# A change to a kernel

A Trainium2 kernel in raw Bass. Each change is traced through the code before it is run; then its result is given, and at the end why.

## The inputs

From the reference program:

~~~python
D_MODEL = 1024
BATCH = 1
SEQ = 128
DEPTH = 2
DEC_BATCH = 1
DEC_SEQ = 256
PAST_LEN = 128
GRID_W = 64
D_CONV = D_MODEL // 4
D_HYENA = D_MODEL // 4
D_ATTN = D_MODEL - D_CONV - D_HYENA
DIFF_DK = 64
N_HEADS = D_ATTN // (2 * DIFF_DK)
DIFF_DV = 2 * DIFF_DK
IN_COLS = 2 * D_CONV + 3 * D_HYENA + 3 * D_ATTN
CONV_WIDTH = 31
SHORT_WIDTH = 3
HYENA_ORDER = 2
HYENA_EMB = 17
HYENA_BANDS = (HYENA_EMB - 1) // 2
HYENA_HIDDEN = 64
HYENA_MIN_DECAY = math.log(1e-2) / 1.5
HYENA_MAX_DECAY = math.log(1e-2) / 0.3
N_EXPERTS = 64
TOP_K = 8
N_GROUPS = 8
TOPK_GROUPS = 4
GROUP_SCORE_TOP = 2
D_EXPERT = 256
D_SHARED = 256
ROUTED_SCALE = 2.5
EXPERT_BLOCK = 128
Q_BLOCK = 128
ROPE_BASE = 10000.0
EPS = 1e-6
N_MOD = 6
kernel_name = 'diff_hymba_flow_step'
~~~

The reference program's inputs, by name, type and shape:

~~~text
x_prompt: float32 [1, 128, 1024]
x_sample: float32 [1, 256, 1024]
cache_k: float32 [1, 2, 4, 128, 128]
cache_v: float32 [1, 2, 4, 128, 128]
c: float32 [1, 1024]
c_ctx: float32 [1024]
w_mod: float32 [2, 1024, 6144]
b_mod: float32 [2, 6144]
g_pre_mix: float32 [2, 1024]
g_post_mix: float32 [2, 1024]
g_pre_ffn: float32 [2, 1024]
g_post_ffn: float32 [2, 1024]
w_in: float32 [2, 1024, 2816]
w_out: float32 [2, 1024, 1024]
conv_w: float32 [2, 31, 256]
conv_b: float32 [2, 256]
conv_ln_g: float32 [2, 256]
conv_ln_b: float32 [2, 256]
hy_short_w: float32 [2, 3, 768]
hy_short_b: float32 [2, 768]
hy_w1: float32 [2, 17, 64]
hy_b1: float32 [2, 64]
hy_w2: float32 [2, 64, 64]
hy_b2: float32 [2, 64]
hy_freq: float32 [2, 64]
hy_w3: float32 [2, 64, 1024]
hy_bias: float32 [2, 2, 256]
lam_q1: float32 [2, 64]
lam_k1: float32 [2, 64]
lam_q2: float32 [2, 64]
lam_k2: float32 [2, 64]
subln_g: float32 [2, 128]
router_w: float32 [2, 1024, 64]
router_b: float32 [2, 64]
exp_w_gate: float32 [2, 64, 1024, 256]
exp_w_up: float32 [2, 64, 1024, 256]
exp_w_down: float32 [2, 64, 256, 1024]
sh_w_gate: float32 [2, 1024, 256]
sh_w_up: float32 [2, 1024, 256]
sh_w_down: float32 [2, 256, 1024]
~~~

## The kernel

This version passes the check below. Parts that the changes do not touch are left out, as marked.

~~~python
import math
from contextlib import ExitStack
import concourse.bass as bass
from concourse import mybir
F32 = mybir.dt.float32
F32R = mybir.dt.float32r
ALU = mybir.AluOpType
ACT = mybir.ActivationFunctionType
AX = mybir.AxisListType.X
P = 128
DM = 1024
KD = DM // P
DEPTH = 2
NT = 3
# ... lines 15 to 33 left out
NU = NPAIR + NFULL
# ... lines 35 to 58 left out
class Own:
    def __init__(self, eng):
        self.eng, self.n = eng, {}
    def sig(self, ins, sem):
        ins.then_inc(sem, 1)
        self.n[id(sem)] = self.n.get(id(sem), 0) + 1
    def wait(self, sem, back=0):
        if self.n.get(id(sem), 0) - back > 0:
            self.eng.wait_ge(sem, self.n[id(sem)] - back)
    def do(self, ins, sem):
        self.sig(ins, sem)
        self.wait(sem)
def build(nc, I, O):
    lam_init = [0.8 - 0.6 * math.exp(-0.3 * l) for l in range(DEPTH)]
    with ExitStack() as ctx:
        def sb(name, shape, dt=F32, c=ctx):
            return c.enter_context(nc.sbuf_tensor(name, shape, dt))
        X = sb("X", [P, NT, DM])
        with ExitStack() as ht:
            HT = sb("HT", [P, KD, TOK], c=ht)
        YH = sb("YH", [P, DM], F32R)
        YL = sb("YL", [P, DM], F32R)
        SCAT = sb("SCAT", [P, 2, TOK], F32R)
        sb("unused", [P, KD * TOK - 2 * DM - 2 * TOK])
# ... lines 83 to 85 left out
        with ExitStack() as o_GROWH:
            GROWH = sb("GROWH", [P, 2, DM], F32R, c=o_GROWH)
        GROW = sb("GROW", [P, 2, DM])
# ... lines 89 to 93 left out
        MODR = sb("MODR", [P, 6, KD, 2])
        ASC = sb("ASC", [P, 2, KD, 2])
        GC = sb("GC", [P, 2, KD, 2])
        ST = sb("ST", [P, 64])
        HALF = sb("HALF", [P, 6])
        with ExitStack() as o_SCRH:
            SCRH = sb("SCRH", [P, DM], F32R, c=o_SCRH)
        SCR = sb("SCR", [P, 1088])
        RSM = sb("RSM", [P, 176])
        NRD = sb("NRD", [P, DEPTH], mybir.dt.int32)
        h_rows = nc.dram_tensor("h_rows", [TOK, DM], F32, kind="Internal").ap()
# ... lines 105 to 121 left out
        with ExitStack() as me:
            with ExitStack() as hs:
                HTOK = sb("HTOK", [P, NT, DM], c=hs)
            YH1 = sb("YH1", [P, DM], F32R, c=me)
            YL1 = sb("YL1", [P, DM], F32R, c=me)
            sb("unused1", [P, (NT - 2) * DM], c=me)
            ACTV = sb("ACTV", [P, DE], c=me)[:, :]
            SGM = sb("SGM", [P, DE], c=me)[:, :]
            XG = sb("XG", [P, 2, DM], c=me)
# ... lines 131 to 152 left out
        RS3 = SCR[:, 0:192].rearrange("p (t e) -> p t e", t=NT)
        SEL = SCR[:, 192:384].rearrange("p (t e) -> p t e", t=NT)
        MAX8 = SCR[:, 384:576].rearrange("p (t g e) -> p t g e", t=NT, g=8)
        CM1 = SCR[:, 576:768].rearrange("p (t i j) -> p t i j", t=NT, i=8)
        CM2 = SCR[:, 768:960].rearrange("p (t i j) -> p t i j", t=NT, i=8)
        MSK = SCR[:, 384:576].rearrange("p (t e) -> p t e", t=NT)
        SELM = SCR[:, 768:960].rearrange("p (t e) -> p t e", t=NT)
        KEYR = SCR[:, 960:1024]
        CMPR = SCR[:, 1024:1088]
# ... lines 162 to 169 left out
        PSB = ctx.enter_context(nc.psum_tensor("PSB", [P, 8 * 512], F32))
        PS = [PSB[:, i * 512:(i + 1) * 512] for i in range(8)]
# ... lines 172 to 186 left out
        FRS = ST[0:64, 40:43]
# ... lines 188 to 191 left out
        MROWS = (GROW[:, 0, :],) + (CO[:, :, :].rearrange("p a b -> p (a b)")[:, 0:DM],) * 3
# ... lines 193 to 201 left out
        XN = (YT[:, :, :].rearrange("p a b -> p (a b)").rearrange("p (t d) -> p t d", t=NT),
              FLT[:, 0:NT * DM].rearrange("p (t d) -> p t d", t=NT))
# ... lines 204 to 210 left out
        YB = ((6, 0, 2), (0, 2, 4))
# ... lines 212 to 233 left out
        def sem(name):
            if name not in sems:
                sems[name] = ctx.enter_context(nc.semaphore(name))
            return sems[name]
        const_in, x_in, par_in, ctx_in, kv_out, y_out = map(
            sem, ("const_in", "x_in", "par_in", "ctx_in", "kv_out", "y_out"))
        chunk_in = [sem(f"chunk_in{i}") for i in range(SLOTS + 1)]
        gu_in = [sem(f"gu_in{b}") for b in range(NBUF)]
        dn_in = [sem(f"dn_in{b}") for b in range(NBUF)]
        rows_in = [sem(f"rows_in{b}") for b in range(2)]
        (h_out, sh_gu, sh_sig, sh_a1, sh_act, sh_at, sh_ah, sh_dn, pe_cnt, pe_sw, pe_perm, a_stk, d_sel, d_sw, d_perm, d_ord,
         d_sort, d_nrd, d_oh, pe_list, d_lst, p_scat, pe_rows, e_low, e_high, pe_gu, a_sig, d_a1, d_act, pe_at, a_at, pe_dn,
         a_yh, d_yl, pe_sc) = map(sem, (
             "h_out", "sh_gu", "sh_sig", "sh_a1", "sh_act", "sh_at", "sh_ah", "sh_dn", "pe_cnt", "pe_sw", "pe_perm", "a_stk",
             "d_sel", "d_sw", "d_perm", "d_ord", "d_sort", "d_nrd", "d_oh", "pe_list", "d_lst", "p_scat", "pe_rows", "e_low",
             "e_high", "pe_gu", "a_sig", "d_a1", "d_act", "pe_at", "a_at", "pe_dn", "a_yh", "d_yl", "pe_sc"))
        class More:
            def __init__(self):
                (self.shift, self.sel, self.onehot, self.lists, self.lst, self.rows_in, self.rows, self.e, self.w_in, self.gu,
                 self.sig, self.a1, self.act, self.at, self.a, self.dn, self.yh, self.yl, self.scat, self.sc) = [
                     sem(f"more_{n}") for n in (
                         "shift", "sel", "onehot", "lists", "lst", "rows_in", "rows", "e", "w_in", "gu", "sig", "a1", "act",
                         "at", "a", "dn", "yh", "yl", "scat", "sc")]
        m = More()
        def turns(eng, l):
            rounds = eng.value_load(NRD[0:1, l:l + 1], min_val=0, max_val=NT)
            if l == 0:
                return rounds, 0
            return rounds, eng.value_load(NRD[0:1, 0:1], min_val=0, max_val=NT)
        (pe_hid, pe_filt, pe_spec, mod_used, mod_half, pe_mod, pe_grow, pe_hT, pe_u, pe_ztr, pe_zspec, pe_conv, pe_ln, pe_qk,
         pe_S, pe_PT, pe_O, pe_OT, pe_y, pe_rt, pe_tk) = map(sem, (
             "pe_hid", "pe_filt", "pe_spec", "mod_used", "mod_half", "pe_mod", "pe_grow", "pe_hT", "pe_u", "pe_ztr", "pe_zspec",
             "pe_conv", "pe_ln", "pe_qk", "pe_S", "pe_PT", "pe_O", "pe_OT", "pe_y", "pe_rt", "pe_tk"))
        (a_hid, a_mod, a_spec, a_cond, a_lam, a_grow, a_ss, a_hT, a_u, a_zt, a_ln, a_qk, a_exp, a_PT, a_oss, a_OT,
         a_yss, a_rt, a_tk, a_col, a_ms, a_yms) = map(sem, (
             "a_hid", "a_mod", "a_spec", "a_cond", "a_lam", "a_grow", "a_ss", "a_hT", "a_u", "a_zt", "a_ln", "a_qk",
             "a_exp", "a_PT", "a_oss", "a_OT", "a_yss", "a_rt", "a_tk", "a_col", "a_ms", "a_yms"))
        (d_cond, d_fr, d_arg, d_filt, d_mod, d_xn, d_hT, d_u, d_cv, d_sc, d_rope, d_ln, d_zs, d_gate,
         d_max, d_P, d_oms, d_on, d_x, d_rt, d_res, d_lam) = map(sem, (
             "d_cond", "d_fr", "d_arg", "d_filt", "d_mod", "d_xn", "d_hT", "d_u", "d_cv", "d_sc",
             "d_rope", "d_ln", "d_zs", "d_gate", "d_max", "d_P", "d_oms", "d_on", "d_x", "d_rt",
             "d_res", "d_lam"))
        a_hh, a_wh, d_hl, d_wl, p_wl = map(sem, ("a_hh", "a_wh", "d_hl", "d_wl", "p_wl"))
        p_half, p_pad, p_pow = map(sem, ("p_half", "p_pad", "p_pow"))
        K_FILT, K_AU, K_DU, K_CV, K_SC, K_ROPE, K_LN, K_ZS, K_GATE, K_P = (
            12, 23, 4, 64, 36, 24, 15, 24, 8, 48)
        ORDER = (4, 5, 6, 7, 8, 9, 0, 1, 2, 3) + tuple(range(10, 19))
        PLACE = {n: i for i, n in enumerate(ORDER)}
        SLOT_USE = (
            [("m", 0), (0, "f1"), (0, "t0")] + [("m", j) for j in (4, 7, 10, 12, 14)] +
            [(1, "f1"), (1, "t0")] + [("m", j) for j in (16, 19, 22)],
            [("m", 1), ("m", 3), (0, "f0"), (0, "t2"), ("m", 6), ("m", 9), (0, "o1"),
             (1, "f0"), (1, "t2"), ("m", 18), ("m", 21), (1, "o1")],
            [("m", 2), (0, "f2"), (0, "t1"), (0, "o0"), (1, "f2"), (1, "t1"), (1, "o0")],
            [("m", j) for j in (5, 8, 11, 13, 15, 17, 20, 23)])
        BEHIND = {3: 1, 7: 4, 8: 5, 9: 6, 10: 7, 11: 8, 12: 10, 13: 11, 14: 12, 15: 13, 19: 16, 20: 17, 21: 18, 22: 19, 23: 20}
        SLOT_OF = {key: (a, i + 1) for a, use in enumerate(SLOT_USE) for i, key in enumerate(use)}
        SECS = ((0, 2), (2, 6), (6, 8), (8, 12))
        GROUP = {s_: g_ for g_, (a_, b_) in enumerate(SECS) for s_ in range(a_, b_)}
        def fill(l, i):
            first = 4 if l == 0 else 16
            return first + i if i < 8 else None, 2 * l + 1 if i == 8 else None
        def pieces(l, i):
            return range(i - 9, i - 8) if 9 <= i < 12 else range(3, 5) if i == 12 else range(5, 7) if i == 13 else range(0)
        AUC = {}
        n_ = 0
        for t_ in ORDER:
# ... lines 301 to 306 left out
        POW, n_ = {}, 0
        for l_ in range(DEPTH):
            first_ = [(l_, "h0")] * NT if l_ == 0 else []
            next_ = [(l_ + 1, "h0")] * NT if l_ + 1 < DEPTH else []
            for key_ in first_ + [(l_, "cn")] + [(l_, "att")] * NUN + [(l_, "y0"), (l_, "h1")] * NT + [(l_, "y1")] * NT + next_:
                n_ += 1
                POW.setdefault(key_, []).append(n_)
        def keys(t):
            return (0, 1) if t == 0 else (P, 3)
        def split_piece(l, q):
            n = ORDER[HALVED[q]]
            a, count = SLOT_OF[l, f"f{n // 4}"]
            cols = slice(a * CHW + (n % 4) * DM, a * CHW + (n % 4 + 1) * DM)
# ... lines 320 to 324 left out
        def _(sp):
# ... lines 326 to 330 left out
            def weight_in(l, name):
                a = SLOT_OF[l, name][0]
                if name[0] == "f":
                    i = int(name[1])
                    src = I["wfm"][l, :, i * CHW:min((i + 1) * CHW, 10 * DM)]
                elif name[0] == "t":
# ... lines 337 to 344 left out
            def free(l, n, dn):
# ... lines 346 to 348 left out
                elif j > 0:
# ... lines 350 to 354 left out
            for l in range(DEPTH):
                if l == 0:
                    mod_in(0)
                    sp.dma_start(PR[:, :], I["par"][0]).then_inc(par_in, 16)
                    mod_in(1)
                    sp.dma_start(X[:, :, :], I["x"]).then_inc(x_in, 16)
# ... lines 361 to 370 left out
                if l > 0:
                    sp.wait_ge(d_x, 6 * l)
# ... lines 373 to 410 left out
                for s, job in enumerate(JOBS):
# ... lines 412 to 421 left out
                    if s == 2 and l + 1 < DEPTH:
                        sp.dma_start(PR[:, :], I["par"][l + 1]).then_inc(par_in, 16)
                sp.wait_ge(pe_dn, 2 * NU * (l + 1))
                sp.wait_ge(d_nrd, l + 1)
                rounds, gone = turns(sp, l)
                with sp.If(rounds > 0):
                    with sp.Fori(0, rounds) as r:
                        with sp.Fori(0, NE) as c:
                            e = sp.value_load(ORD[0:1, bass.ds(c, 1)], min_val=0, max_val=NE - 1)
                            sp.wait_ge(m.sc, (r + gone) * NE + c + 1)
# ... lines 432 to 434 left out
                sp.wait_ge(m.sc, (rounds + gone) * NE + 1)
            for t in range(NT):
                sp.wait_ge(d_x, 6 * (DEPTH - 1) + 4 + t)
                dst = O["op"][0] if t == 0 else O["os"][0, (t - 1) * P:t * P]
                sp.dma_start(dst, X[:, t, :]).then_inc(y_out, 16)
            sp.wait_ge(y_out, 16 * NT)
            sp.wait_ge(kv_out, 32 * DEPTH)
            sp.wait_ge(h_out, 16 * NT * DEPTH)
        @block.gpsimd
        def _(pool):
# ... lines 445 to 447 left out
            own.do(nc.gpsimd.memset(HALF[:, 5:6], DM * EPS), p_half)
            def power(src_ready, n, a, w):
                pool.wait_ge(src_ready, n)
                own.sig(nc.gpsimd.tensor_tensor(ST[:, a + w:a + w + 1], ST[:, a:a + 1], HALF[:, 0:1], ALU.pow), p_pow)
            def gather(l, s):
# ... lines 453 to 455 left out
                pool.indirect_dma_start(XG[:, s % 2, :], None, h_rows,
                                        bass.IndirectOffsetOnAxis(ap=IDX[:, s:s + 1], axis=0),
                                        bounds_check=TOK - 1, oob_is_err=False).then_inc(rows_in[s % 2], 16)
            def scat(l, s):
                if s >= 2:
                    pool.wait_ge(pe_sc, NU * l + s - 1)
                nc.gpsimd.tensor_scalar(SCAT[:, s % 2, :], cst("iota"), LSTT[:, s:s + 1], None, ALU.is_equal).then_inc(p_scat, 1)
            def more_pool(l, rounds, gone):
                passed = [0]
                def after(sem, n):
                    pool.wait_ge(sem, n)
                    c = passed[0] = (passed[0] + 1) % PASSED.shape[1]
                    nc.gpsimd.tensor_tensor(PASSED[:, c:c + 1], HALF[0:1, 0:1], HALF[0:1, 0:1], ALU.mult)
                with pool.If(rounds > 0):
                    with pool.Fori(0, rounds) as r:
                        with pool.Fori(0, NE) as c:
                            after(m.sc, (r + gone) * NE + c + 1)
                            nc.gpsimd.tensor_copy(RHF[:, :, 0:1], WFLAT[:, :, bass.ds(c, 1)])
                            nc.gpsimd.tensor_copy(PCOL[:, :], POSF[:, :, bass.ds(c, 1)].rearrange("p t a -> p (t a)")).then_inc(m.sel, 1)
                            after(m.sel, (r + gone) * NE + c + 1)
# ... lines 476 to 478 left out
                            after(m.lst, 3 * ((r + gone) * NE + c + 1))
                            pool.indirect_dma_start(XG[:, 0, :], None, h_rows,
                                                    bass.IndirectOffsetOnAxis(ap=IDXF[:, 0:1], axis=0)).then_inc(m.rows_in, 16)
                            nc.gpsimd.tensor_scalar(SCAT[:, 0, :], cst("iota"), LF[:, 1:2], None, ALU.is_equal).then_inc(m.scat, 1)
                        after(m.onehot, 3 * ((r + gone) * NE + NE))
                        nc.gpsimd.tensor_scalar(POSF[:, :, :], POSF[:, :, :], -float(P), None, ALU.add).then_inc(m.shift, 1)
                        after(m.shift, r + gone + 1)
            def mixture_pool(l):
# ... lines 487 to 500 left out
                rounds, gone = turns(pool, l)
                pool.wait_ge(pe_sc, NU * (l + 1))
                more_pool(l, rounds, gone)
# ... lines 504 to 510 left out
            def power_y(l, r, t):
                power(a_yms, 6 * l + 3 * r + t + 1, 12 + t, 3)
# ... lines 513 to 515 left out
            for l in range(DEPTH):
# ... lines 517 to 521 left out
                own.sig(nc.gpsimd.tensor_tensor(ST[:, 60:63], ST[:, 60:63], HALF[:, 0:3], ALU.pow), p_pow)
# ... lines 523 to 530 left out
                if l + 1 < DEPTH:
# ... lines 532 to 535 left out
        def _(pe):
# ... lines 537 to 546 left out
            def mod_chunk(j):
# ... lines 548 to 554 left out
                elif sec == first and part == 0:
# ... lines 556 to 566 left out
            def hidden(l, n):
                if n == 0:
                    pe.wait_ge(par_in, 16 * (l + 1))
# ... lines 570 to 648 left out
            def conv_root(l):
                pe.wait_ge(p_pow, POW[l, "cn"][0])
                for t in range(NT):
                    mm = nc.tensor.matmul(PS[5][:, t * P:(t + 1) * P], ST[:, 60 + t:61 + t].to_broadcast([P, P]), ident,
# ... lines 653 to 666 left out
            def gate_rows(l, r, cond):
                if cond == 1:
                    pe.wait_ge(a_grow, 4 * (2 * l + r) + 2)
# ... lines 670 to 685 left out
            def to_tokens(l, t):
                features_done(l, 1, t)
                for half in range(2):
                    for k in range(4):
                        mm = nc.tensor.transpose(PS[YB[0][t] + half][:, k * P:(k + 1) * P],
# ... lines 691 to 702 left out
            def w_out(l, t, hf, first=0, last=8):
# ... lines 704 to 707 left out
                for f in range(first, last):
                    mm = nc.tensor.matmul(PS[YB[0][t] + hf][:, :], YT[:, f, t * P:(t + 1) * P], w[:, f, :],
# ... lines 710 to 748 left out
            def u_tile(l, i):
# ... lines 750 to 754 left out
                if n < 10:
                    w = RING[:, a * CHW + (n % 4) * DM:a * CHW + (n % 4 + 1) * DM].rearrange("p (k f) -> p k f", k=KD)
# ... lines 757 to 794 left out
            def rows(l, s, h):
# ... lines 796 to 799 left out
                for c in range(4):
                    k = 4 * h + c
                    mm = nc.tensor.transpose(PS[7][:, c * P:(c + 1) * P], XG[:, s % 2, k * P:(k + 1) * P], ident)
                mm.then_inc(pe_rows, 1)
            def scatter(l, s, pieces):
# ... lines 805 to 813 left out
                if 5 in pieces:
                    mm.then_inc(pe_sc, 1)
# ... lines 816 to 864 left out
            def shared_down(l, t, hf):
                if t == 0 and hf == 0:
                    pe.wait_ge(dn_in[0], 16 * loads(l, 0))
                if t == 2 and hf == 0:
                    pe.wait_ge(a_grow, 8 * (l + 1))
# ... lines 870 to 873 left out
            def mixture_pe(l):
# ... lines 875 to 881 left out
                        nc.tensor.matmul(PS[4][:, a * NE:(a + 1) * NE], cst("before") if c == a else cst("mean"), SELM[:, c, :],
                                         start=(c == 0), stop=(c == a))
# ... lines 884 to 926 left out
                rounds, gone = turns(pe, l)
# ... lines 928 to 930 left out
                with pe.If(rounds > 0):
                    with pe.Fori(0, rounds) as r:
                        with pe.Fori(0, NE) as c:
                            n = (r + gone) * NE + c + 1
# ... lines 935 to 940 left out
                            for k in range(KD):
                                mm = nc.tensor.transpose(PS[6 + k // 4][:, (k % 4) * P:(k % 4 + 1) * P], XG[:, 0, k * P:(k + 1) * P], ident)
# ... lines 943 to 962 left out
            for l in range(DEPTH):
# ... lines 964 to 979 left out
                for i in range(19):
                    if i not in HALVED:
                        u_tile(l, i)
                    elif i == 2:
# ... lines 984 to 987 left out
                    elif i > 3:
# ... lines 989 to 1014 left out
                for i in range(NUN + 2):
# ... lines 1016 to 1042 left out
                    if 1 <= i <= NUN:
# ... lines 1044 to 1046 left out
                        for k in range(kn):
                            if t == 0:
                                v = QKV[:, 0, 1024 + h * P:1024 + (h + 1) * P]
                            elif k == 0:
# ... lines 1051 to 1075 left out
                pe.wait_ge(a_grow, 8 * l + 4)
# ... lines 1077 to 1096 left out
        def _(act):
            own = Own(act)
            sc = nc.scalar
            def grow(l, r, cond):
                g = GROW[:, :, :].rearrange("t c (q k) -> t c k q", k=KD)
                act.wait_ge(pe_grow, 2 * (2 * l + r) + cond + 1)
                for b in range(2):
                    own.sig(sc.activation(g[:, cond, 4 * b:4 * b + 4, :],
                                          PS[(2, 4)[r] + b][:, :].rearrange("t (k q) -> t k q", k=4), ACT.Copy), a_grow)
            def squares(l, r, t):
                if l + r > 0:
                    act.wait_ge(d_x, 6 * l + 3 * r - 3 + t + 1)
                else:
                    act.wait_ge(x_in, 16)
                own.wait(a_ss)
                own.wait(a_yss)
                own.sig(sc.activation(SQ[:, 0:DM], X[:, t, :], ACT.Square, accum_out=ST[:, t:t + 1]), a_ss)
                own.wait(a_ss)
                act.wait_ge(p_half, 3)
                own.sig(sc.activation(ST[:, 3 + t:4 + t], ST[:, t:t + 1], ACT.Identity, bias=HALF[:, 4:5], scale=1.0 / DM), a_ms)
            def features(l, r, t):
                act.wait_ge(pe_hT, 6 * (2 * l + r) + 2 * t + 1)
                c = 0 if t == 0 else 1
                for k in range(4):
                    own.sig(sc.activation(HT[:, k, t * P:(t + 1) * P], PS[FTB[r][t]][:, k * P:(k + 1) * P], ACT.Identity,
                                          bias=MODC[:, 3 * r, k, c:c + 1], scale=ASC[:, r, k, c:c + 1]), a_hT)
            def y_squares(l, r, t):
                if r == 0:
                    act.wait_ge(pe_y, 6 * l + 2 * t + 2)
                own.wait(a_yss)
                own.wait(a_ss)
                own.sig(sc.activation(SQ[:, 0:DM], PSB[:, YB[r][t] * 512:YB[r][t] * 512 + DM], ACT.Square,
                                      accum_out=ST[:, 18 + t:19 + t]), a_yss)
                own.wait(a_yss)
                own.sig(sc.activation(ST[:, 12 + t:13 + t], ST[:, 18 + t:19 + t], ACT.Identity, bias=HALF[:, 5:6]), a_yms)
            def tokens(l, t):
                for hf in range(2):
                    act.wait_ge(pe_tk, 6 * l + 2 * t + hf + 1)
                    own.sig(sc.activation(HTOK[:, t, hf * 512:(hf + 1) * 512], PS[YB[0][t] + hf][:, :], ACT.Copy), a_tk)
            def shared_sig(l, t):
                act.wait_ge(sh_gu, NT * l + t + 1)
                sc.activation(SGM, PS[6][:, 0:DE], ACT.Sigmoid).then_inc(sh_sig, 1)
            def shared_turned(l, t):
                act.wait_ge(sh_at, NT * l + t + 1)
                sc.activation(AT[:, :, :].rearrange("p j s -> p (j s)"), PS[7][:, 0:DE], ACT.Copy).then_inc(sh_ah, 1)
            def rows(l, s):
                act.wait_ge(pe_rows, 2 * (NU * l + s) + 1)
                sc.activation(EX2[:, s % 2, 0:4, :].rearrange("p k s -> p (k s)"), PS[7][:, :], ACT.Copy).then_inc(e_low, 1)
            def mixture_act(l):
                shared_turned(l, 0)
                shared_sig(l, 1)
                act.wait_ge(pe_sw, l + 1)
                sc.activation(STK[:, :, :].rearrange("p t s -> p (t s)"), PS[5][:, 0:NT * P], ACT.Copy).then_inc(a_stk, 1)
                shared_turned(l, 1)
                shared_sig(l, 2)
                grow(l, 1, 0)
                shared_turned(l, 2)
                grow(l, 1, 1)
                rows(l, 0)
                for s in range(NU):
                    if s + 1 < NU:
                        rows(l, s + 1)
                    act.wait_ge(pe_gu, NU * l + s + 1)
                    sc.activation(SGM, PS[6][:, 0:DE], ACT.Sigmoid).then_inc(a_sig, 1)
                    act.wait_ge(pe_at, NU * l + s + 1)
                    sc.activation(AT[:, :, :].rearrange("p j s -> p (j s)"), PS[7][:, 0:DE], ACT.Copy).then_inc(a_at, 1)
                    for hf in range(2):
                        act.wait_ge(pe_dn, 2 * (NU * l + s) + hf + 1)
# ... lines 1165 to 1173 stand in the diff
                            n = (r + gone) * NE + c + 1
                            act.wait_ge(m.rows, n)
                            for h in range(2):
                                sc.activation(EX2[:, 0, 4 * h:4 * h + 4, :].rearrange("p k s -> p (k s)"), PS[6 + h][:, :],
                                              ACT.Copy).then_inc(m.e, 1)
                            act.wait_ge(m.gu, n)
                            sc.activation(SGM, PS[6][:, 0:DE], ACT.Sigmoid).then_inc(m.sig, 1)
                            act.wait_ge(m.at, n)
                            sc.activation(AT[:, :, :].rearrange("p j s -> p (j s)"), PS[7][:, 0:DE], ACT.Copy).then_inc(m.a, 1)
                            act.wait_ge(m.dn, n)
                            for hf in range(2):
                                sc.activation(YH[:, hf * 512:(hf + 1) * 512], PS[6 + hf][:, :], ACT.Copy).then_inc(m.yh, 1)
                act.wait_ge(m.sc, (rounds + gone) * NE + 1)
            act.wait_ge(const_in, 16)
            act.wait_ge(d_cond, 1)
            own.sig(sc.activation(COND[:, :, 6:8], cst("cond").rearrange("p (k c) -> p k c", k=KD), ACT.Sigmoid), a_cond)
            def mod_rows(g):
                for hf in (1, 0):
                    if hf == 1:
                        act.wait_ge(mod_half, g + 1)
                    else:
                        act.wait_ge(mod_used, 2 * SECS[g][1])
                    sc.activation(MROWS[g][:, hf * 512:(hf + 1) * 512], PS[ROWB[g] + hf][:, :], ACT.Copy).then_inc(a_mod, 1)
            def mod_column(g):
# ... lines 1198 to 1200 left out
                dst = MODR[:, 0:2] if g == 2 else MODC[:, first % 6:first % 6 + n]
                sc.activation(dst.rearrange("p s k c -> p k s c"),
                              PS[COLB[g]][:, 0:2 * KD * n].rearrange("p (k s c) -> p k s c", k=KD, s=n), ACT.Copy).then_inc(a_col, 1)
            def hidden(l, n):
                act.wait_ge(d_arg, 8 * l + 4 * (n + 1))
                own.sig(sc.activation(HID[:, 3 + n, :], HID[:, 2, :], ACT.Sin, scale=2 * math.pi), a_hid)
# ... lines 1207 to 1216 left out
            def high(l, q):
                a, count, whole, low, high_ = split_piece(l, q)
                act.wait_ge(chunk_in[a], 16 * count)
                if q == 0:
                    act.wait_ge(d_x, 6 * l)
# ... lines 1222 to 1225 left out
            def u_out(l, i):
# ... lines 1227 to 1233 left out
                elif n < 10:
# ... lines 1235 to 1247 left out
            for l in range(DEPTH):
                act.wait_ge(par_in, 16 * (l + 1))
# ... lines 1250 to 1270 left out
                own.sig(sc.activation(ST[:, 34:36], ST[:, 32:34], ACT.Exp), a_lam)
# ... lines 1272 to 1274 left out
                own.wait(a_hT)
                for t in range(NT):
                    sc.activation(HTHF[:, t * DM:(t + 1) * DM], HTF[:, t * DM:(t + 1) * DM], ACT.Copy).then_inc(a_hh, 1)
# ... lines 1278 to 1292 left out
                for i in range(NUN + 2):
# ... lines 1294 to 1298 left out
                    if i == 5:
                        act.wait_ge(d_ln, K_LN * l + 9)
                        for c in range(2):
                            own.sig(sc.activation(SG[:, c, :], CN[:, c, :], ACT.Exp, scale=-1.0), a_ln)
                    if i < NUN:
# ... lines 1304 to 1306 left out
                        for c in range(2):
                            act.wait_ge(d_max, 4 * (NUN * l + i) + 2 * c + 2)
                            own.sig(sc.activation(EX[:, i % 2, c, 0:kn * P], PS[c][:, 0:kn * P], ACT.Exp,
                                                  bias=ST[:, 46 + 2 * (i % 2) + c:47 + 2 * (i % 2) + c], scale=DK ** -0.5,
                                                  accum_out=ST[:, 50 + 2 * (i % 2) + c:51 + 2 * (i % 2) + c]), a_exp)
# ... lines 1312 to 1316 left out
                    if 1 <= i <= NUN:
                        act.wait_ge(pe_O, NUN * l + u + 1)
                        own.wait(a_oss)
                        own.sig(sc.activation(SCR[:, 0:P], PS[3][:, 0:P], ACT.Square,
                                              accum_out=ST[:, 56 + u % 2:57 + u % 2]), a_oss)
                    if i >= 2:
# ... lines 1323 to 1325 left out
                        own.sig(sc.activation(YT[:, 4 + h, t * P:(t + 1) * P], PS[4][:, 0:P], ACT.Identity,
                                              scale=ST[:, 38:39]), a_OT)
                own.wait(a_oss)
# ... lines 1329 to 1351 left out
            for t in range(NT):
                y_squares(DEPTH - 1, 1, t)
        @block.vector
        def _(dve):
            own = Own(dve)
            v = nc.vector
            do, sig = own.do, own.sig
            def normalise(l, r, t):
                dve.wait_ge(p_pow, POW[l, f"h{r}"][t])
                sig(v.tensor_scalar(XN[r][:, t, :], X[:, t, :], ST[:, 6 + t:7 + t], None, ALU.mult), d_xn)
            def features(l, r, t):
                c = 0 if t == 0 else 1
                dve.wait_ge(pe_hT, 6 * (2 * l + r) + 2 * t + 2)
                for k in range(4, 8):
                    sig(v.tensor_scalar(HT[:, k, t * P:(t + 1) * P], PS[FTB[r][t] + 1][:, (k - 4) * P:(k - 3) * P],
                                        ASC[:, r, k, c:c + 1], MODC[:, 3 * r, k, c:c + 1], ALU.mult, ALU.add), d_hT)
            def residual(l, r, t):
                dve.wait_ge(p_pow, POW[l, f"y{r}"][t])
                c = 0 if t == 0 else 1
                dve.wait_ge(a_grow, 4 * (2 * l + r) + 2 * (c + 1))
                for hf in range(2):
                    cols = slice(hf * 512, (hf + 1) * 512)
                    do(v.scalar_tensor_tensor(out=SCR[:, cols], in0=PS[YB[r][t] + hf][:, :], scalar=ST[:, 15 + t:16 + t],
# ... lines 1375 to 1380 stand in the diff
                    for g in range(8):
                        sig(v.max(MAX8[:, t, g, :], SEL[:, t, 8 * g:8 * g + 8]), d_rt)
                own.wait(d_rt)
                do(v.tensor_tensor(GSC, MAX8[:, :, :, 0], MAX8[:, :, :, 1], ALU.add), d_rt)
                gj = GSC.unsqueeze(2).to_broadcast([P, NT, 8, 8])
                gi = GSC.unsqueeze(3).to_broadcast([P, NT, 8, 8])
                tri = cst("tri").rearrange("p (i j) -> p i j", i=8).unsqueeze(1).to_broadcast([P, NT, 8, 8])
                sig(v.tensor_tensor(CM1, gj, gi, ALU.is_gt), d_rt)
                do(v.tensor_tensor(CM2, gj, gi, ALU.is_equal), d_rt)
                do(v.tensor_tensor(CM2, CM2, tri, ALU.mult), d_rt)
                do(v.tensor_tensor(CM1, CM1, CM2, ALU.add), d_rt)
                do(v.tensor_reduce(RNK, CM1, AX, ALU.add), d_rt)
                do(v.tensor_scalar(RNK, RNK, 4.0, None, ALU.is_lt), d_rt)
                do(v.tensor_scalar(PEN, RNK, BIG, -BIG, ALU.mult, ALU.add), d_rt)
                msk = MSK.rearrange("p t (g e) -> p t g e", g=8)
                sel = SEL.rearrange("p t (g e) -> p t g e", g=8)
                do(v.tensor_tensor(msk, sel, RNK.unsqueeze(3).to_broadcast([P, NT, 8, 8]), ALU.mult), d_rt)
                do(v.tensor_tensor(msk, msk, PEN.unsqueeze(3).to_broadcast([P, NT, 8, 8]), ALU.add), d_rt)
                for t in range(NT):
                    sig(v.max(TOP[:, t, :], MSK[:, t, :]), d_rt)
                own.wait(d_rt)
                for t in range(NT):
                    sig(v.match_replace(SELM[:, t, :], TOP[:, t, :], MSK[:, t, :], REPL), d_rt)
                own.wait(d_rt)
# ... lines 1405 to 1437 left out
            def place():
# ... lines 1439 to 1446 left out
                own.wait(d_sort)
# ... lines 1448 to 1455 left out
                own.wait(d_sort)
# ... lines 1457 to 1490 left out
            def mixture_dve(l):
# ... lines 1492 to 1504 left out
                lst(l, 2)
                def high(s):
                    dve.wait_ge(pe_rows, 2 * (NU * l + s + 1))
                    v.tensor_copy(EX2[:, s % 2, 4:8, :].rearrange("p k s -> p (k s)"), PS[7][:, :]).then_inc(e_high, 1)
                high(0)
                for s in range(NU):
                    if s + 3 < NU:
                        onehot(l, s + 3)
                    if s + 1 < NU:
                        high(s + 1)
                    if s + 3 < NU:
                        lst(l, s + 3)
                    dve.wait_ge(a_sig, NU * l + s + 1)
                    dve.wait_ge(d_lst, LSTN * (NU * l + s + 1))
                    v.scalar_tensor_tensor(out=ACTV, in0=PS[6][:, 0:DE], scalar=LSTW[:, s:s + 1], in1=SGM,
                                           op0=ALU.mult, op1=ALU.mult).then_inc(d_a1, 1)
                    dve.wait_ge(d_a1, NU * l + s + 1)
                    v.tensor_tensor(ACTV, PS[6][:, DE:2 * DE], ACTV, ALU.mult).then_inc(d_act, 1)
                    for hf in range(2):
                        dve.wait_ge(a_yh, 2 * (NU * l + s) + hf + 1)
                        v.tensor_tensor(YLb[s % 2][:, hf * 512:(hf + 1) * 512], PS[6 + hf][:, :],
# ... lines 1526 to 1533 stand in the diff
                            n = (r + gone) * NE + c + 1
                            dve.wait_ge(m.lists, n)
                            v.tensor_copy(IDXF[:, 0:1], PS[7][:, 1:2]).then_inc(m.lst, 1)
                            v.tensor_copy(LF[:, 1:2], PS[7][:, 1:2]).then_inc(m.lst, 1)
                            v.tensor_copy(LF[:, 0:1], PS[7][:, 0:1]).then_inc(m.lst, 1)
                            dve.wait_ge(m.sig, n)
                            dve.wait_ge(m.lst, 3 * n)
                            v.scalar_tensor_tensor(out=ACTV, in0=PS[6][:, 0:DE], scalar=LF[:, 0:1], in1=SGM,
                                                   op0=ALU.mult, op1=ALU.mult).then_inc(m.a1, 1)
                            dve.wait_ge(m.a1, n)
                            v.tensor_tensor(ACTV, PS[6][:, DE:2 * DE], ACTV, ALU.mult).then_inc(m.act, 1)
                            for hf in range(2):
                                dve.wait_ge(m.yh, 2 * n)
                                v.tensor_tensor(YL[:, hf * 512:(hf + 1) * 512], PS[6 + hf][:, :],
                                                YH[:, hf * 512:(hf + 1) * 512].bitcast(F32), ALU.subtract).then_inc(m.yl, 1)
                dve.wait_ge(m.sc, (rounds + gone) * NE + 1)
            do(v.memset(COND[:, :, :], 0.0), d_cond)
            dve.wait_ge(const_in, 16)
            sig(v.tensor_reduce(FOLD[:, :], ident.rearrange("p (j c) -> p c j", c=MT)[:, 0:8, :], AX, ALU.add), d_cond)
            dve.wait_ge(a_cond, 1)
            do(v.tensor_tensor(COND[:, :, 6:8], COND[:, :, 6:8], cst("cond").rearrange("p (k c) -> p k c", k=KD), ALU.mult), d_cond)
            def modulation(l, first, last, src):
                dve.wait_ge(a_col, {(0, 2): 1, (0, 6): 2, (1, 2): 3, (1, 6): 4}[l, last])
                do(v.tensor_tensor(MODC[:, first:last].rearrange("p s k c -> p (s k) c"),
                                   src[:, first:last].rearrange("p s k c -> p (s k) c"),
                                   par("bmod")[:, first * KD:last * KD].unsqueeze(2).to_broadcast([P, (last - first) * KD, 2]), ALU.add), d_mod)
            def scale(r):
                gpre = par(f"gpre{r + 1}").unsqueeze(2).to_broadcast([P, KD, 2])
                do(v.tensor_scalar(ASC[:, r, :, :], MODC[:, 3 * r + 1, :, :], 1.0, None, ALU.add), d_mod)
                do(v.tensor_tensor(ASC[:, r, :, :], ASC[:, r, :, :], gpre, ALU.mult), d_mod)
            def gates(r):
                gpost = par(f"gpost{r + 1}").unsqueeze(2).to_broadcast([P, KD, 2])
                do(v.scalar_tensor_tensor(out=GC[:, r, :, :], in0=MODC[:, 3 * r + 2, :, :], scalar=math.sqrt(DM), in1=gpost,
# ... lines 1567 to 1585 left out
            def short(l, g):
# ... lines 1587 to 1590 left out
                for w in range(3):
                    for c in (2 * g, 2 * g + 1):
                        for first, n, off in ((0, P, 0), (P, 256, P + 1)):
# ... lines 1594 to 1597 left out
                            else:
                                own.wait(d_sc, 3)
                                sig(v.scalar_tensor_tensor(out=dst, in0=src, scalar=sw[:, c, w:w + 1], in1=dst,
                                                           op0=ALU.mult, op1=ALU.add), d_sc)
                own.wait(d_sc)
# ... lines 1603 to 1608 left out
            def taps(first, last):
                cw = par("cw").rearrange("p (c w) -> p c w", c=2)
                for w in range(first, last):
                    for c in range(2):
# ... lines 1613 to 1615 left out
                        else:
                            own.wait(d_cv, 1)
                            sig(v.scalar_tensor_tensor(out=CA[:, c, :], in0=src, scalar=cw[:, c, w:w + 1], in1=CA[:, c, :],
                                                       op0=ALU.mult, op1=ALU.add), d_cv)
            def conv_bias():
                own.wait(d_cv)
# ... lines 1622 to 1624 left out
            def rope(l, c):
                for t in (1, 2):
# ... lines 1627 to 1632 left out
                    own.wait(d_rope)
# ... lines 1634 to 1637 left out
                    own.wait(d_rope)
# ... lines 1639 to 1644 left out
            def low_tokens(l):
                for t in range(NT):
                    dve.wait_ge(a_hh, NT * l + t + 1)
                    cols = slice(t * DM, (t + 1) * DM)
                    v.tensor_tensor(HTLF[:, cols], HTF[:, cols], HTHF[:, cols].bitcast(F32), ALU.subtract).then_inc(d_hl, 1)
            def z_spectra(l, o):
                for q in range(NT):
                    dve.wait_ge(pe_zspec, 2 * NT * l + NT * o + q + 1)
                    z = PS[q][:, :].rearrange("p (a n) -> p a n", a=2)
                    own.wait(d_zs)
# ... lines 1655 to 1658 left out
            def z_gate(l, o):
# ... lines 1660 to 1663 left out
                    do(v.scalar_tensor_tensor(out=z, in0=z, scalar=bias, in1=PS[c][:, 0:TOK], op0=ALU.mult, op1=ALU.add), d_gate)
                    dst = z if o == 0 else YT[:, 2 + c, :]
                    sig(v.tensor_tensor(dst, z, CO[:, 2 + 2 * o + c, :], ALU.mult), d_gate)
                own.wait(d_gate)
            for l in range(DEPTH):
                dve.wait_ge(par_in, 16 * (l + 1))
                def scalars():
                    do(v.tensor_scalar(FRS[:, 0:1], par("fr", 64), 1.0 / (2 * math.pi), None, ALU.mult), d_fr)
                    do(v.tensor_scalar(FRS[:, 1:3], par("hb", 64), FRS[:, 0:1], None, ALU.mult), d_fr)
                    do(v.tensor_scalar(ST[:, 38:39], par("subln"), 1.0 - lam_init[l], None, ALU.mult), d_fr)
                    lam = par("lam")
                    do(v.tensor_tensor(FW[:, 0:P], lam[:, 0:P], lam[:, P:2 * P], ALU.mult), d_fr)
                    do(v.tensor_reduce(ST[:, 32:34], FW[:, 0:P].rearrange("p (a b) -> p a b", a=2), AX, ALU.add), d_fr)
                if l == 0:
                    scalars()
                    hidden(l, 0)
                    for t in range(NT):
                        normalise(l, 0, t)
                    hidden(l, 1)
                    modulation(l, 0, 2, MODC)
                    scale(0)
# ... lines 1685 to 1696 stand in the diff
                    features(l, 0, 1)
                    features(l, 0, 2)
                    scalars()
                dve.wait_ge(a_lam, l + 1)
                do(v.tensor_scalar(ST[:, 36:37], ST[:, 35:36], ST[:, 34:35], -lam_init[l], ALU.subtract, ALU.add), d_lam)
                low(l, 0)
                if l > 0:
                    hidden(l, 0)
                low_tokens(l)
                low(l, 1)
                if l > 0:
                    hidden(l, 1)
                for t in range(NT):
                    filters(l, t)
                short(l, 0)
                short(l, 1)
                short(l, 2)
                dve.wait_ge(p_pad, 6 * (l + 1))
                gated(l, 0)
                gated(l, 1)
                own.wait(d_u)
# ... lines 1718 to 1731 left out
                own.wait(d_ln)
# ... lines 1733 to 1735 left out
                do(v.tensor_scalar(ST[:, 60:63], PS[2][:, 0:NT], EPS, None, ALU.add), d_ln)
                def late_norm(n):
                    if n == 0:
# ... lines 1739 to 1741 left out
                        own.wait(d_ln)
# ... lines 1743 to 1751 left out
                for i in range(NUN + 2):
                    if 1 <= i <= NUN:
# ... lines 1754 to 1757 left out
                        do(v.reciprocal(ST[:, 28:29], ST[:, 51 + 2 * b:52 + 2 * b]), d_P)
                        do(v.scalar_tensor_tensor(out=ST[:, 30:31], in0=ST[:, 50 + 2 * b:51 + 2 * b], scalar=ST[:, 36:37],
                                                  in1=ST[:, 28:29], op0=ALU.mult, op1=ALU.mult), d_P)
                        if u >= 2:
                            dve.wait_ge(pe_PT, NUN * l + u - 1)
                        sig(v.scalar_tensor_tensor(out=PD[:, b, 0:kn * P], in0=EX[:, b, 1, 0:kn * P], scalar=ST[:, 30:31],
                                                   in1=EX[:, b, 0, 0:kn * P], op0=ALU.mult, op1=ALU.add), d_P)
                        sig(v.scalar_tensor_tensor(out=ST[:, 58 + b:59 + b], in0=ST[:, 50 + 2 * b:51 + 2 * b], scalar=EPS,
                                                   in1=ST[:, 50 + 2 * b:51 + 2 * b], op0=ALU.mult, op1=ALU.mult), d_P)
                    if i >= 2:
                        b = i % 2
                        dve.wait_ge(a_oss, NUN * l + i - 1)
                        own.wait(d_P)
                        do(v.scalar_tensor_tensor(out=ST[:, 24 + 2 * b:25 + 2 * b], in0=ST[:, 56 + b:57 + b], scalar=1.0 / P,
                                                  in1=ST[:, 58 + b:59 + b], op0=ALU.mult, op1=ALU.add), d_oms)
                    if i < NUN:
                        kn = keys(units[i][0])[1]
                        b = i % 2
                        for c in range(2):
                            m0 = 42 + 2 * b + c
                            dve.wait_ge(pe_S, 2 * (NUN * l + i) + c + 1)
                            do(v.tensor_reduce(ST[:, m0:m0 + 1], PS[c][:, 0:kn * P], AX, ALU.max), d_max)
                            do(v.tensor_scalar(ST[:, m0 + 4:m0 + 5], ST[:, m0:m0 + 1], -(DK ** -0.5), None, ALU.mult), d_max)
                    if i >= 2:
# ... lines 1782 to 1784 left out
                            dve.wait_ge(pe_OT, NUN * l + u - 1)
                        dve.wait_ge(p_pow, POW[l, "att"][u])
                        do(v.tensor_scalar(ON[:, b, :], PS[3][:, 0:P], ST[:, 25 + 2 * b:26 + 2 * b], None, ALU.mult), d_on)
                    if i in (4, 6, 7):
                        late_norm((4, 6, 7).index(i))
                    if i == 10:
                        modulation(l, 2, 6, MODC)
                        gates(0)
                        scale(1)
                        gates(1)
                dve.wait_ge(kv_out, 32 * (l + 1))
                tables()
                residual(l, 0, 0)
                normalise(l, 1, 0)
                features(l, 1, 0)
                residual(l, 0, 1)
                normalise(l, 1, 1)
                features(l, 1, 1)
                residual(l, 0, 2)
                normalise(l, 1, 2)
# ... lines 1805 to 1812 stand in the diff
    import numpy as np
    c = {"ident": np.eye(P), "mean": np.full((P, P), 1.0 / 256), "tri": np.tile((np.arange(8)[None] < np.arange(8)[:, None]).reshape(1, 64), (P, 1))}
    dec = np.abs(np.linspace(math.log(1e-2) / 1.5, math.log(1e-2) / 0.3, 256, dtype=np.float32)).astype(np.float64)
    feats, wins = [], []
    for tag, L in (("1", 128), ("2", 256)):
        t = np.arange(L)
        ang = np.pi * np.outer(t, t + 0.5) / L
        n = L // P
        for name, m in (("cf", np.cos(ang)), ("sf", np.sin(ang))):
            c[name + tag] = m.reshape(n, P, L).transpose(1, 0, 2).reshape(P, n * L)
        for name, m in (("ci", np.cos(ang).T / L), ("si", np.sin(ang).T / L)):
            c[name + tag] = m.reshape(n, P, L).transpose(1, 0, 2).reshape(P, n * L)
        lin = np.linspace(0.0, 1.0, L, dtype=np.float32)
        bands = np.linspace(1e-4, 7, 8, dtype=np.float32)
        a = (np.float32(2.0 * math.pi / L) * np.arange(L, dtype=np.float32)[:, None] * bands[None, :]).astype(np.float32)
        feats.append(np.concatenate([lin[:, None], np.cos(a), -np.sin(a)], axis=1).T)
        wins.append(np.exp(-lin.astype(np.float64)[:, None] * dec[None]).reshape(n, P, 256))
    w = np.concatenate(wins)
    w0 = w.copy()
    w0[0, 0] = 0.0
    w0[1, 0] = 0.0
# ... lines 1834 to 1844 left out
def kernel(**inputs):
# ... lines 1846 to 1855 left out
    par = np.zeros((DEPTH, P, NPAR), np.float32)
    def put(name, m):
        par[:, :m.shape[1], PAR[name][0]:PAR[name][1]] = m.reshape(DEPTH, m.shape[1], -1)
    def chan(a, n):
        a = a.reshape(DEPTH, -1, n, P)
        return a.transpose(0, 3, 2, 1)
    for name, key in (("gpre1", "g_pre_mix"), ("gpost1", "g_post_mix"), ("gpre2", "g_pre_ffn"), ("gpost2", "g_post_ffn")):
        put(name, x[key].reshape(DEPTH, P, KD))
    put("bmod", x["b_mod"].reshape(DEPTH, 6, P, KD).transpose(0, 2, 1, 3))
# ... lines 1865 to 1877 left out
    put("hyb", x["hy_bias"].reshape(DEPTH, 4, P).transpose(0, 2, 1))
# ... lines 1879 to 1881 left out
    put("rw", x["router_w"].reshape(DEPTH, P, KD * NE))
    put("rb", np.repeat(x["router_b"][:, None, :], P, axis=1))
    wmod = x["w_mod"].reshape(DEPTH, P, 2, 4, 6, P, KD).transpose(0, 4, 2, 1, 3, 6, 5)
    wmod = np.ascontiguousarray(wmod).reshape(DEPTH, NMOD, P, CHW)
    win = x["w_in"].reshape(DEPTH, P, KD, 22, P)
    fm = win[:, :, :, [0, 2, 1, 3, 4, 5, 6, 7, 8, 9]].transpose(0, 1, 3, 2, 4)
    fm = np.ascontiguousarray(fm).reshape(DEPTH, P, 10 * DM)
    tm = x["w_in"][:, :, 1280:].reshape(DEPTH, P, KD, 3, 512).transpose(0, 3, 1, 2, 4)
    tm = np.ascontiguousarray(tm).reshape(DEPTH, 3, P, CHW)
    wo = x["w_out"].reshape(DEPTH, 8, P, 2, 512).transpose(0, 3, 2, 1, 4)
    wo = np.ascontiguousarray(wo).reshape(DEPTH, 2, P, CHW)
    tok = np.concatenate([x["x_prompt"][0], x["x_sample"][0]], axis=0).reshape(NT, P, DM).transpose(1, 0, 2)
# ... lines 1894 to 1906 left out
~~~

## The check

Each version is built for the chip and then run in the instruction-level simulator with its race detector on. The run must end, and the outputs must be finite and agree with the reference within bounds. A version can fail by a data race, a semaphore race, a deadlock, NaN or inf, wrong values, a read of memory that it has not written, or a refusal by the build. The simulator fills memory that was never written with NaN and refuses most reads of bytes that still belong to an earlier tile.

## Change 1, to the kernel above

~~~diff
--- before.py
+++ after.py
@@ -1165,9 +1165,9 @@
                         if hf == 0 and s >= 2:
                             act.wait_ge(pe_sc, NU * l + s - 1)
                         sc.activation(YHb[s % 2][:, hf * 512:(hf + 1) * 512], PS[6 + hf][:, :], ACT.Copy).then_inc(a_yh, 1)
-                act.wait_ge(pe_sc, NU * (l + 1))
                 act.wait_ge(d_nrd, l + 1)
                 rounds, gone = turns(act, l)
+                act.wait_ge(pe_sc, NU * (l + 1))
                 with act.If(rounds > 0):
                     with act.Fori(0, rounds) as r:
                         with act.Fori(0, NE) as c:
@@ -1375,6 +1375,17 @@
                                               in1=GROW[:, c, cols], op0=ALU.mult, op1=ALU.mult), d_res)
                     ins = v.tensor_tensor(X[:, t, cols], X[:, t, cols], SCR[:, cols], ALU.add)
                     do(ins, d_x if hf == 1 else d_res)
+            PRODUCT = (XG[:, 1, :], XG[:, 0, :], SCR[:, 0:DM])
+            def weigh(l, t):
+                c = 0 if t == 0 else 1
+                if t < 2:
+                    dve.wait_ge(a_grow, 4 * (2 * l + 1) + 2 * (c + 1))
+                sig(v.tensor_tensor(PRODUCT[t], PSB[:, YB[1][t] * 512:YB[1][t] * 512 + DM], GROW[:, c, :], ALU.mult), d_res)
+            def join(l, t):
+                dve.wait_ge(p_pow, POW[l, "y1"][t])
+                own.wait(d_res)
+                do(v.scalar_tensor_tensor(out=X[:, t, :], in0=PRODUCT[t], scalar=ST[:, 15 + t:16 + t], in1=X[:, t, :],
+                                          op0=ALU.mult, op1=ALU.add), d_x)
             def route():
                 do(v.tensor_tensor(SEL, RS3, par("rb").unsqueeze(1).to_broadcast([P, NT, NE]), ALU.add), d_rt)
                 for t in range(NT):
@@ -1526,8 +1537,12 @@
                                         YHb[s % 2][:, hf * 512:(hf + 1) * 512].bitcast(F32), ALU.subtract).then_inc(d_yl, 1)
                     if s == 0:
                         excess(l)
+                if l + 1 < DEPTH:
+                    dve.wait_ge(par_in, 16 * (l + 2))
+                    modulation(l + 1, 0, 2, MODR)
+                    scale(0)
+                rounds, gone = turns(dve, l)
                 dve.wait_ge(pe_sc, NU * (l + 1))
-                rounds, gone = turns(dve, l)
                 with dve.If(rounds > 0):
                     with dve.Fori(0, rounds) as r:
                         with dve.Fori(0, NE) as c:
@@ -1685,12 +1700,13 @@
                     for t in range(NT):
                         features(l, 0, t)
                 else:
-                    modulation(l, 0, 2, MODR)
-                    scale(0)
-                    residual(l - 1, 1, 0)
-                    residual(l - 1, 1, 1)
+                    weigh(l - 1, 0)
+                    weigh(l - 1, 1)
+                    join(l - 1, 0)
+                    weigh(l - 1, 2)
+                    join(l - 1, 1)
                     normalise(l, 0, 0)
-                    residual(l - 1, 1, 2)
+                    join(l - 1, 2)
                     normalise(l, 0, 1)
                     features(l, 0, 0)
                     normalise(l, 0, 2)
@@ -1805,8 +1821,12 @@
                 features(l, 1, 2)
                 shared(l, 0)
                 mixture_dve(l)
-            for t in range(NT):
-                residual(DEPTH - 1, 1, t)
+            weigh(DEPTH - 1, 0)
+            weigh(DEPTH - 1, 1)
+            join(DEPTH - 1, 0)
+            weigh(DEPTH - 1, 2)
+            join(DEPTH - 1, 1)
+            join(DEPTH - 1, 2)
 _EXPERTS = ("exp_w_gate", "exp_w_up", "exp_w_down", "sh_w_gate", "sh_w_up", "sh_w_down")
 _OUTS = (("op", (1, 128, 1024)), ("os", (1, 256, 1024)), ("ok", (1, 2, 4, 128, 128)), ("ov", (1, 2, 4, 128, 128)))
 def _constants():
~~~

### Trace

1. The diff, hunk by hunk.
- ACT `mixture_act`: the wait on `pe_sc` moves below `d_nrd` and `turns`.
- DVE helpers: `PRODUCT` (`XG[:, 1]`, `XG[:, 0]`, `SCR[:, 0:DM]`); `weigh` reads two PSUM banks and `GROW`, and signals `d_res`; `join` waits on `p_pow` and `d_res`, updates `X`, and signals `d_x`.
- DVE `mixture_dve`: for `l + 1 < DEPTH`, a `par_in` wait, `modulation(l + 1, 0, 2, MODR)` and `scale(0)` are added; `turns` moves above the `pe_sc` wait.
- DVE layer start, l = 1: modulation and scale are removed; three `residual` calls become three `weigh` and three `join` calls.
- DVE end: the same replacement for the last layer.

2. ACT hunk. `act.wait_ge(d_nrd, l + 1)` still precedes `turns(act, l)`, so the register load sees a finished NRD. The `pe_sc` wait still stands before `act.If`. Neither wait is lost.

3. DVE `turns` before `pe_sc`. Who orders the load of NRD after its write? `excess(l)` runs at s = 0. At s = 1 and later DVE executes `dve.wait_ge(d_a1, NU * l + s + 1)`, an increment made by an instruction behind `excess` on the same strict FIFO engine. The load is therefore after the write, and the removed order was not the only one.

4. `par_in`. Loads give 16 for layer 0 and 32 for `I["par"][l + 1]`, issued at SP job s = 2. The new wait at l = 0 is `16 * (0 + 2)` = 32. It stands after the whole `s` loop of DVE, so DVE holds back nothing that SP job 2 could need from that loop. It closes.

5. `modulation(1, 0, 2, MODR)` waits for `a_col` at 3, the column with g = 2. Does ACT produce it before its own end of layer 0? The calls of `mod_column` are in left-out lines. Slot 0 uses `("m", 12)` and `("m", 14)` before `(1, "f1")`, which is consistent with chunks 12 to 15 in layer 0, but the deciding lines are not printed. With rounds = 0, the printed DVE work in the extra loop would not hold ACT in any case. No finding rests here.

6. `d_mod` counts. For l = 0: `modulation` 1, `scale(0)` 2, then at i = 10 `modulation`, `gates(0)`, `scale(1)`, `gates(1)`; then the layer 1 group. The group only moves earlier, with nothing on `d_mod` between old and new places, so every absolute count keeps its meaning. The overwritten `MODC[:, 0:2]` and `ASC[:, 0]` were last read by the layer 0 `features(l, 0, t)`. ACT did those before its `a_yh` increments, for which DVE has waited. `ASC[:, 1]` and `MODC[:, 3]` are untouched.

7. `d_x` counts. `residual` gave one `d_x` per tile; `join` gives one per tile, in order 0, 1, 2. At l = 1, `squares` waits for 6 - 3 + t + 1 = 4, 5, 6, which are the three joins. SP waits for 10, 11, 12 at the end, also the joins. `d_res` drops from nine increments per set to three; its printed waits use `Own`, which counts the actual increments.

8. `p_pow` order. `POW` places all three "y1" before the three next "h0". `join(0)`, `join(1)`, `normalise(0)`, `join(2)` keeps the old order of waits, so no cycle arises from it.

9. Product buffers. `XG[:, 0]` and `XG[:, 1]` were last read by PE transposes before the last `pe_sc`, or before the last `m.sc` with extra rounds. DVE waits for `pe_sc >= NU * (l + 1)` and `m.sc >= (rounds + gone) * NE + 1` before any `weigh`. Reads in `join` follow `own.wait(d_res)`. `SCR` is written by `weigh(2)` after `join(0)`, which does not read it. Whether `SQ` shares bytes with XG is in left-out lines.

10. Operands of `weigh`. One PSUM input of 1024 fp32 per partition (two banks), one SBUF input, SBUF output. The Trainium skill's PSUM page allows one tensor input from PSUM on VectorE. `join` takes SBUF tensors and a [P,1] scalar. Legal. The mathematics is (y·g)·s + X against the earlier (y·s)·g + X, which differs only by rounding. `GROW`: t = 0 waits for `4 * (2l + 1) + 2`, t = 1 for +4, and t = 2 uses c = 1, already covered.

11. PSUM contents. Is the final scatter in the banks before `weigh`? The `m.sc` wait of step 9 includes the last extra scatter, and `pe_sc` the last regular one. PE writes are ordered before the read.

12. Who else reads those banks then? ACT `y_squares(l, 1, t)` executes `sc.activation(SQ[:, 0:DM], PSB[:, YB[r][t] * 512:YB[r][t] * 512 + DM], ACT.Square, ...)`. With `YB[1] = (0, 2, 4)`, tile 0 uses banks 0 and 1, tile 1 banks 2 and 3, tile 2 banks 4 and 5, on all 128 partitions. `weigh(l, 0)` reads banks 0 and 1 on the same partitions.

13. Before the change `residual` began with `dve.wait_ge(p_pow, POW[l, "y1"][t])`. Pool's power waits for `a_yms`, and ACT issues that only after `own.wait(a_yss)`, hence after the Square finished. That chain separated the two engines on each bank pair. `weigh` has only the `a_grow` wait, met in the mixture phase long before. `join` keeps `p_pow`, but `join` does not touch PSUM.

14. Last layer by hand, with l = 1, where the ACT lines are printed. ACT leaves `mixture_act` on `m.sc >= (rounds + gone) * NE + 1` and goes to `y_squares(1, 1, 0)`; for r = 1 there is no `pe_y` wait, and the `own.wait` calls concern old ACT work. DVE leaves `mixture_dve` on the same `m.sc` value and goes to `weigh(1, 0)`. Both start at nearly the same moment on bank 0. By the pages' rates, ACT takes about 0.83 ns per element and DVE about 1.04 ns, so 1024 elements overlap for most of 0.9 µs. `weigh(1, 1)` and `y_squares(1, 1, 1)` then meet on banks 2 and 3.

15. Is read against read harmless? The Trainium skill's PSUM page says no: ScalarE and VectorE reads of one bank and one quadrant at once raise `PSUM_COLLISION`, and colliding readers mostly get wrong data. The printed code elsewhere keeps apart: `features` gives ACT bank `FTB` and DVE `FTB + 1`, and DVE waits on `a_sig` before `PS[6]`. Whether the race detector reports two reads as a bank conflict is not stated by the code, so some doubt stays.

16. Weighing. Counts, operands, parameters and product buffers close on printed lines, except the place of `mod_column` for g = 2 and of `SQ`. The one unordered pair on printed lines is ACT `y_squares` against DVE `weigh` on banks 0 to 5, first met by tile 0 at the end of layer 0 or at the latest in the last layer. The forecast is a PSUM bank conflict between two engines; a pass remains likely enough if the detector does not count reads against reads.

Verdict before the run: it fails with a data race (chance of passing: 46 in 100).

### Result

The version failed with a data race.

~~~text
PsumBankConflict: PSUM bank conflict (core 0): DVE READ(PSB) and the earlier Activation READ(PSB) both use PSUM bank 0, partitions 0-31, and nothing orders them: the earlier instruction is Activation instruction #366 and engine DVE is only synchronized with Activation instructions through #365.
Prior Instruction I-11550 : ACT Activation wait:S[a_ss]>=6 out=[dt.float32@QT_set:[[1536, 128], [1, 1024]], dt.float32@ST_set+18:[[64, 128], [1, 1]]] in=[dt.float32@PSB_set:[[4096, 128], [1, 1024]], 0, 1, 0] func=ActivationFunctionType.Square  update:S[a_yss]++1
Current Instruction I-14054 : DVE TensorTensor wait:S[a_grow]>=6 out=[dt.float32@XG_set+1024:[[2048, 128], [1, 1024]]] in=[dt.float32@PSB_set:[[4096, 128], [1, 1024]], dt.float32@GROW_set:[[2048, 128], [1, 1024]]] op=AluOpType.mult  update:S[d_res]++1
~~~

## Trying a fix

Steps 12 to 14 found this fault. DVE's read is `weigh(0, 0)`: output XG+1024 and wait `a_grow` >= 6. ACT #366, a Square out of PSB, is its partner; DVE knows ACT only through #365. Each `weigh` needs its own tile's `a_yss` count, 6 * l + 4 + t.

~~~diff
--- before.py
+++ after.py
@@ -1379,4 +1379,5 @@
             def weigh(l, t):
                 c = 0 if t == 0 else 1
+                dve.wait_ge(a_yss, 6 * l + 4 + t)
                 if t < 2:
                     dve.wait_ge(a_grow, 4 * (2 * l + 1) + 2 * (c + 1))
~~~

The new wait puts each `weigh` behind the Square on its bank pair, in both layers. Printed `power_y` counts the paired `a_yms` as 6 * l + 3 * r + t + 1, giving the same numbers. `weigh` of tile 1 now precedes `join` of tile 0, so left-out ACT code must not need `d_x` earlier; the three consecutive "y1" entries make that unlikely. An overlap of `SQ` or a later load with XG may still be hidden. A pass is favoured. Chance of passing: 75 in 100.

The patched version passed the check.

The pass confirms `a_yss` at 4, 5, 6 for layer 0 and 10, 11, 12 for layer 1; the patched version was not run on a chip. The patch cures the fault with a real order. It gives up the overlap of each Square with `weigh` of the same tile, which the bank rule forbids; `weigh` still stands ahead of the `p_pow` wait. Waiting for `a_yms` at the same counts would also order them. The forecast guessed at left-out ACT code; the run bore it out and showed no overlap of `SQ` with XG.

## Why change 1 failed

The Trainium skill's PSUM page gives the deciding rule: two engines may not access one bank and quadrant at the same time, two reads included. Before the change, `residual` waited for `POW[l, "y1"][t]` ahead of its PSUM read. The change left that wait in `join`, which reads no PSUM.

A chip would be harmed if the reads overlap: the page measures `PSUM_COLLISION` and wrong data for ScalarE read against VectorE read. That overlap was not run here.

The trace in hindsight. The forecast of a data race was right, and steps 12 and 13 decided it. Recounted: `d_x` 4, 5, 6 and 10, 11, 12; `d_res` nine before the change and three after, which the patched version keeps. The result settles the doubt of step 15: the detector does count a read against a read. It also shows the meeting already at layer 0, which step 16 allowed. Step 3 rested on the left-out body of `excess`. Step 5 left the place of `mod_column` open, and step 9 the place of `SQ`; the message puts the Square's output in `QT_set`, not `XG_set`. The start at nearly the same moment in step 14 was an estimate.

To carry over. When a PSUM read is split off from a wait chain so that it can start earlier, list every other engine's access to the same bank and quadrant, reads too, and find what orders each one: a wait at or before the early instruction on its own engine, or a wait by the other engine that comes after it.
